# A change to a kernel

A Trainium2 kernel in Tile. Each change is traced through the code before it is run; then its result is given, and at the end why.

## The inputs

From the reference program:

~~~python
D_MODEL = 1024
BATCH = 1
SEQ = 512
DEPTH = 2
DEC_BATCH = 8
DEC_SEQ = 4
PAST_LEN = 4096
PAGE_SIZE = 128
HEAD_DIM = 64
N_HEADS = D_MODEL // HEAD_DIM
N_KV_HEADS = 4
Q_PER_KV = N_HEADS // N_KV_HEADS
WINDOW = 128
BLOCK = 128
C_CONV = D_MODEL
CONV_K = 31
D_FF = 2816
D_Q = N_HEADS * HEAD_DIM
D_KV = N_KV_HEADS * HEAD_DIM
D_IN = D_Q + 2 * D_KV + 2 * C_CONV + 2 * D_MODEL
SPLITS = (D_Q, D_Q + D_KV, D_Q + 2 * D_KV, D_Q + 2 * D_KV + 2 * C_CONV)
ALPHA = (2 * DEPTH) ** 0.25
BETA = (8 * DEPTH) ** -0.25
LN_EPS = 1e-5
ATTN_SCALE = HEAD_DIM ** -0.5
NEG_INF = -1e30
kernel_name = "hybrid_swa_sink_conformer_conv_deepnorm_step"
_drawn_inputs = setup_inputs
def setup_inputs(seed: int = 0) -> dict:
    key = jax.random.key(seed)
    ks = jax.random.split(key, 32)
    f32 = jnp.float32
    def w(k, shape, fan_in, scale=1.0):
        return jax.random.normal(k, shape, f32) * (fan_in ** -0.5) * scale
    def gain(k, shape):
        return 1.0 + 0.01 * jax.random.normal(k, shape, f32)
    def bias(k, shape):
        return 0.01 * jax.random.normal(k, shape, f32)
    L = DEPTH
    return {
        "x_prompt": jax.random.normal(ks[0], (BATCH, SEQ, D_MODEL), f32),
        "x_sample": jax.random.normal(ks[1], (DEC_BATCH, DEC_SEQ, D_MODEL), f32),
        "cache_k": jax.random.normal(ks[2], (L, DEC_BATCH, WINDOW, N_KV_HEADS, HEAD_DIM), f32),
        "cache_v": jax.random.normal(ks[3], (L, DEC_BATCH, WINDOW, N_KV_HEADS, HEAD_DIM), f32),
        "state_conv": 0.5 * jax.random.normal(ks[4], (L, DEC_BATCH, CONV_K - 1, C_CONV), f32),
        "ffn1_up": w(ks[5], (L, D_MODEL, 2 * D_FF), D_MODEL),
        "ffn1_down": w(ks[6], (L, D_FF, D_MODEL), D_FF, BETA),
        "ln1_g": gain(ks[7], (L, D_MODEL)),
        "ln1_b": bias(ks[8], (L, D_MODEL)),
        "w_in": w(ks[9], (L, D_MODEL, D_IN), D_MODEL),
        "b_in": bias(ks[10], (L, D_IN)),
        "attn_sinks": 0.5 * jax.random.normal(ks[11], (L, N_HEADS), f32),
        "conv_dw_w": w(ks[12], (L, CONV_K, C_CONV), CONV_K),
        "conv_dw_b": bias(ks[13], (L, C_CONV)),
        "conv_ln_g": gain(ks[14], (L, C_CONV)),
        "conv_ln_b": bias(ks[15], (L, C_CONV)),
        "w_attn_out": w(ks[16], (L, D_Q, D_MODEL), D_Q),
        "w_conv_out": w(ks[17], (L, C_CONV, D_MODEL), C_CONV),
        "w_out": w(ks[18], (L, D_MODEL, D_MODEL), D_MODEL, BETA),
        "ln2_g": gain(ks[19], (L, D_MODEL)),
        "ln2_b": bias(ks[20], (L, D_MODEL)),
        "ffn2_up": w(ks[21], (L, D_MODEL, 2 * D_FF), D_MODEL),
        "ffn2_down": w(ks[22], (L, D_FF, D_MODEL), D_FF, BETA),
        "ln3_g": gain(ks[23], (L, D_MODEL)),
        "ln3_b": bias(ks[24], (L, D_MODEL)),
    }
def setup_inputs(seed=0):
    import zlib
    import numpy as np
    out = dict(_drawn_inputs(seed))
    spreads = {}
    factors = {'ln1_g': 4.092,
     'ln1_b': 3.926,
     'b_in': 5.143,
     'attn_sinks': 33.612,
     'conv_dw_b': 8.0,
     'conv_ln_g': 64.0,
     'conv_ln_b': 64.0,
     'ln2_g': 4.087,
     'ln2_b': 11.07,
     'ln3_g': 11.314,
     'ln3_b': 11.963}
    for name, (base, spread) in spreads.items():
        noise = np.random.default_rng([zlib.crc32(name.encode()), seed]).standard_normal(out[name].shape)
        drawn = base * np.exp(spread * noise) if base else spread * noise
        out[name] = __import__('jax').numpy.asarray(drawn.astype(out[name].dtype))
    for name, factor in factors.items():
        out[name] = (out[name] * factor).astype(out[name].dtype)
    return out
~~~

## The kernel

This version passes the check below. Parts that the changes do not touch are left out, as marked.

~~~python
from collections import deque
from contextlib import ExitStack
import numpy as np
import concourse.bass as bass
import concourse.tile as tile
from concourse import mybir
from concourse._compat import with_exitstack
from concourse.masks import make_identity
F32 = mybir.dt.float32
F32R = mybir.dt.float32r
BF16 = mybir.dt.bfloat16
I32 = mybir.dt.int32
AF = mybir.ActivationFunctionType
ALU = mybir.AluOpType
DM = 1024
SEQ = 512
DEPTH = 2
DB = 8
DS = 4
NS = DB * DS
NT = SEQ + NS
HT = NT // 2
HD = 64
NH = 16
NKV = 4
WIN = 128
KC = 31
DFF = 2816
DQ = NH * HD
DKV = NKV * HD
ALPHA = (2 * DEPTH) ** 0.25
EPS = 1e-5
BIG = 2.0 ** 110
O_K = DQ
O_V = DQ + DKV
O_U = DQ + 2 * DKV
O_UG = O_U + DM
O_GA = O_U + 2 * DM
O_GC = O_GA + DM
V_LN1G, V_LN1B, V_BIN, V_CB, V_CG, V_CBETA, V_LN2G, V_LN2B, V_LN3G, V_LN3B = (
    0, 8, 16, 60, 68, 76, 84, 92, 100, 108)
NVEC = 116
NKS = DB * WIN + NS
GROUPS = (3, 3, 3, 2)
QB = 4
QT = HT // QB
RS_SEED, RS_A, RS_B = 0x5F1FFFF9, 2.38924456, 0.703952253
SL = 7
SLOPES = (2.0 ** (-8.0 * np.arange(1, NH + 1) / NH)).astype(np.float32)
def shape_constants():
    import ml_dtypes
    r = np.arange(128)[:, None]
    c = np.arange(256)[None, :]
    dist = 128 + r - c
    nd = np.where((dist >= 0) & (dist <= WIN), -dist, -BIG).astype(np.float32)
    sb = np.full((128, NKS), -BIG, np.float32)
    p = np.arange(128)
    b, j = (p % NS) // DS, p % DS
    for q in range(128):
        for cc in range(WIN):
            if cc >= j[q]:
                sb[q, b[q] * WIN + cc] = -(WIN + j[q] - cc)
        for i in range(DS):
            if i <= j[q]:
                sb[q, DB * WIN + b[q] * DS + i] = -(j[q] - i)
    qs = np.zeros((128, 8), np.float32)
    ns = np.zeros((128, 4), np.float32)
    for u in range(2):
        for t in range(4):
            for par in range(2):
                s = np.float64(SLOPES[8 * u + 4 * par + t])
                qs[par * 64:(par + 1) * 64, 4 * u + t] = HD ** -0.5 / s
    for n in range(4):
        for t in range(4):
            ns[t * NS:(t + 1) * NS, n] = -SLOPES[4 * n + t]
    bf = ml_dtypes.bfloat16
    return {"c_nd": nd.astype(bf), "c_sb": sb.astype(bf), "c_qs": qs, "c_ns": ns}
class Ker:
    def __init__(self, ctx, tc, a):
        self.tc, self.nc, self.a = tc, tc.nc, a
        pool = lambda n, b, **k: ctx.enter_context(tc.tile_pool(name=n, bufs=b, **k))
        self.cp = pool("cp", 1)
        self.wp = pool("wp", 2)
        self.fp = pool("fp", 6)
        self.sp = pool("sp", 4)
        self.pp = pool("pp", 36)
        self.mp = pool("mp", 4)
        self.ps2 = pool("ps2", 3, space=bass.MemoryType.PSUM)
        self.ps1 = pool("ps1", 2, space=bass.MemoryType.PSUM)
        self.n = 0
        self.bg = deque()
        self.te = self.tv = 0.0
        self.later = deque()
        self.last = {}
    def nm(self, s):
        self.n += 1
        return f"{s}{self.n}"
    def pair(self, dt=F32):
        return self.pp.tile([128, 2, NT], dt, tag="pair", name=self.nm("pr"))
    def f1(self, dt=F32, shape=None):
        return self.fp.tile(shape or [128, 2, HT], dt, tag="f1", name=self.nm("f"))
    def st(self, dt=F32):
        return self.sp.tile([128, HT], dt, tag="st", name=self.nm("st"))
    def att(self, shape, dt=F32):
        return self.pp.tile(shape, dt, tag="pair", name=self.nm("at"))
    def sm(self, dt=F32):
        return self.mp.tile([128, 4], dt, tag="sm", name=self.nm("sm"))
    def p2(self, shape=None):
        return self.ps2.tile(shape or [128, 2, 512], F32, tag="ps2", name=self.nm("pa"))
    def p1(self, shape=None):
        return self.ps1.tile(shape or [128, 512], F32, tag="ps1", name=self.nm("pb"))
    def pump(self, k=None):
        while self.bg and (self.tv + 1.2 <= self.te if k is None else k > 0):
            self.bg.popleft()()
            self.tv += 1.2
            k = None if k is None else k - 1
    def plan(self):
        a, out = self.a, []
        def std(key, w, c0, r0=0, kk=8):
            def load(dst, w=w):
                src = w[r0:r0 + kk * 128, c0:c0 + 256].rearrange("(k p) c -> p k c", p=128)
                return self.nc.sync.dma_start(dst, src)
            out.append((key, kk, load))
        def qpiece(key, w, u, t0):
            def load(dst):
                d = dst.rearrange("p k (t b e) -> p k t b e", t=2, b=2)
                for tt in range(2):
                    src = w[:, 512 * u + 64 * (t0 + tt):512 * u + 512].rearrange("(k p) c -> p k c", p=128)
                    for ab in range(2):
                        self.nc.sync.dma_start(d[:, :, tt, ab, :], src[:, :, 256 * ab:256 * ab + 64])
            out.append((key, 8, load))
        def opiece(key, w, c0):
            def load(dst):
                for ab in range(2):
                    src = w[:, c0:c0 + 256].rearrange("(u b t e) c -> e b u t c", u=2, b=2, t=4)
                    for u in range(2):
                        self.nc.sync.dma_start(dst[64 * ab:64 * ab + 64, 4 * u:4 * u + 4, :], src[:, ab, u])
            out.append((key, 8, load))
        def ffn(l, f):
            up, dn = a[f + "_up"][l], a[f + "_down"][l]
            for key in self.ffn_order():
                if key[0] == "dn":
                    g, p = key[1:]
                    std((l, f) + key, dn, p * 256, r0=g * 768, kk=2 * GROUPS[g])
                else:
                    std((l, f) + key, up, (DFF if key[0] == "u" else 0) + key[1] * 256)
# ... lines 147 to 166 left out
    def ffn_order(self):
        o = []
        for g, n in enumerate(GROUPS):
            for i in range(n):
                o += [("a", 3 * g + i), ("u", 3 * g + i)]
                if i == 0 and g > 0:
                    o += [("dn", g - 1, p) for p in range(4)]
        o += [("dn", len(GROUPS) - 1, p) for p in range(4)]
        return o
    def mix_order(self):
        o = [("k", 0), ("ug", 0), ("ua", 0), ("v", 0), ("q", 0), ("q", 1), ("ug", 1), ("ua", 1),
             ("q", 2), ("q", 3), ("ug", 2), ("ua", 2), ("ug", 3), ("ua", 3)]
        for p in range(4):
            o += [("ga", p), ("ao", p)]
        for kind in ("gc", "co", "wo"):
            o += [(kind, p) for p in range(4)]
        return o
    def prep(self, pin=False, first=False):
# ... lines 185 to 187 left out
        raw = self.wp.tile([128, 8, 256], F32, tag="raw", name=self.nm("raw"))
# ... lines 189 to 192 left out
        for k in range(0, kk, 4):
            n = min(4, kk - k)
            src = raw[:, k:k + n, :]
            wh = self.pp.tile([128, 4, 256], F32R, tag="pair", name=self.nm("wh"))
            wl = self.pp.tile([128, 4, 256], F32R, tag="pair", name=self.nm("wl"))
# ... lines 198 to 203 left out
    def after(self, ins, key):
        if key in self.last:
            self.tc.add_manual_dep(
                ins.ins, self.last[key].ins.name,
                mybir.DependencyInfo(mybir.DependencyClass.NoSync, mybir.DependencyReason.DATA), reason=key)
    def ahead(self, n):
        while self.loaded < min(self.pi + n, len(self.pieces)):
            self.prep(True)
    def W(self, *key, la=2):
        while self.loaded < min(self.pi + la, len(self.pieces)):
            self.prep()
        k, ms, kk = self.ready.popleft()
        assert k == key, (k, key)
        self.pi += 1
        return ms, kk
    def unit(self, w, xs, hf):
        ms, kk = w
        ps = self.p2()
# ... lines 222 to 237 left out
    def split(self, hi, lo, src):
        ins = self.nc.scalar.copy(hi, src)
        self.nc.vector.tensor_tensor(lo, src, hi.bitcast(F32), op=ALU.subtract)
        return ins
    def ln_sum(self, acc, Y, hf, p):
        hs = slice(hf * HT, (hf + 1) * HT)
        if p:
            a = acc[0][:, :, hs]
            self.nc.vector.tensor_tensor(a, Y[0][:, :, hs] if p == 1 else a, Y[p][:, :, hs], op=ALU.add)
    def ln_fin(self, acc, Y, hf, emit):
# ... lines 248 to 265 left out
        def scale():
# ... lines 267 to 272 left out
            new = lambda: self.sp.tile([128, QB], F32, tag="nw", name=self.nm("nw"))[:QT]
# ... lines 274 to 300 left out
    def ln_out(self, X, l, vg, vb, func=AF.Identity):
        vec = self.vec[l]
        def emit(p, y, hs):
            xf = self.f1()
            for m in range(2):
                c = 2 * p + m
                self.nc.scalar.activation(xf[:, m], y[:, m, hs], func,
                                          scale=vec[:, vg + c:vg + c + 1], bias=vec[:, vb + c:vb + c + 1])
            xh, xl = X[p]
            self.split(xh[:, :, hs], xl[:, :, hs], xf)
        return emit
    def hl(self):
        return self.pair(F32R), self.pair(F32R)
    def residual(self, X):
        Y = []
        for xh, xl in X:
            y = self.pair()
            self.nc.scalar.mul(y, xh.bitcast(F32), ALPHA)
            self.nc.vector.scalar_tensor_tensor(y, xl.bitcast(F32), ALPHA, y, op0=ALU.mult, op1=ALU.add)
            Y.append(y)
        return Y
    def ffn(self, l, f, X, vg, vb, last):
        nc = self.nc
        H = {}
        Y = []
        def silu(w, hf):
            ps = self.unit(w, X, hf)
            sa = self.f1()
            self.last["up"] = nc.scalar.activation(sa, ps, AF.Silu)
            return sa
        def gated(w, h, hf, sa):
            hs = slice(hf * HT, (hf + 1) * HT)
            ps = self.unit(w, X, hf)
            nc.vector.tensor_tensor(sa, ps, sa, op=ALU.mult)
            self.split(h[0][:, :, hs], h[1][:, :, hs], sa)
        def new_h(g):
            h = self.hl()
            H.setdefault(g, []).append(h)
            return h
        def up(g, i):
            j = 3 * g + i
            w = self.W(l, f, "a", j, la=3 if j < 9 else 2)
            sa = [silu(w, hf) for hf in range(2)]
            w = self.W(l, f, "u", j, la=3 if j < 9 else 2)
            h = new_h(g)
            for hf in range(2):
                gated(w, h, hf, sa[hf])
        def up_first():
            ws = [self.W(l, f, k, j, la=4 - 2 * j - (k == "u")) for j in range(2) for k in ("a", "u")]
            hs = [new_h(0) for j in range(2)]
            for hf in range(2):
                for j in range(2):
                    gated(ws[2 * j + 1], hs[j], hf, silu(ws[2 * j], hf))
        def down_unit(w, g, p, hf):
            hs = slice(hf * HT, (hf + 1) * HT)
            ps = self.unit(w, H[g], hf)
            nc.vector.scalar_tensor_tensor(Y[p][:, :, hs], ps, 0.5, Y[p][:, :, hs], op0=ALU.mult, op1=ALU.add)
        def down(g):
            for p in range(4):
                w = self.W(l, f, "dn", g, p)
                for hf in range(2):
                    down_unit(w, g, p, hf)
            del H[g]
# ... lines 364 to 380 left out
        def pre(hf):
            sa = silu(wa, hf)
            if hf == 0:
                self.ahead(4)
                ws.extend(self.W(l, f, "dn", 3, p, la=1) for p in range(4))
            gated(wu, h, hf, sa)
            if hf == 1:
                self.ahead(2)
        return self.tail(lambda p, hf: down_unit(ws[p], 3, p, hf), 0, Y, None if last else X, l, vg, vb, pre)
    def flush(self):
        while self.later:
            self.later.popleft()()
    def tail(self, un, first, Y, XN, l, vg, vb, pre=None):
        emit = self.final_out(l, vg, vb) if XN is None else self.ln_out(XN, l, vg, vb)
        acc = self.pair(), self.pair()
# ... lines 396 to 417 left out
    def final_out(self, l, vg, vb):
        vec = self.vec[l]
        def emit(p, y, hs):
            for m in range(2):
                c = 2 * p + m
                self.nc.scalar.activation(y[:, m, hs], y[:, m, hs], AF.Identity,
                                          scale=vec[:, vg + c:vg + c + 1], bias=vec[:, vb + c:vb + c + 1])
        return emit
# ... lines 426 to 438 left out
    def setup(self):
        nc, a, cp = self.nc, self.a, self.cp
        t = lambda s, d, n: cp.tile(s, d, tag=n, name=n)
        self.ident = t([128, 128], F32, "ident")
        make_identity(nc, self.ident)
        self.ones = t([128, 128], F32, "ones")
        nc.vector.memset(self.ones, 1.0 / DM)
        X = [self.hl() for _ in range(4)]
        xin = []
        for b in range(5):
            n = 128 if b < 4 else NS
            xi = self.att([128, 8, 128])
            src = a["x_prompt"][0, b * 128:(b + 1) * 128, :] if b < 4 else \
                a["x_sample"].rearrange("b j d -> (b j) d")
            dma = nc.sync.dma_start(xi[:n].rearrange("p c d -> p (c d)"), src)
            if b:
                self.tc.keep_in_program_order(dma)
            xin.append(xi)
            if b == 2:
                self.prep(first=True)
        for b in range(5):
            n = 128 if b < 4 else NS
            ps = self.p2([128, 8, 128])
            for c in range(8):
                nc.tensor.transpose(ps[:, c, :n], xin[b][:n, c, :], self.ident[:n, :n])
            for p in range(4):
                xh, xl = X[p]
                sl = slice(b * 128, b * 128 + n)
                self.split(xh[:, :, sl], xl[:, :, sl], ps[:, 2 * p:2 * p + 2, :n])
        return X
    def setup2(self):
        nc, a, cp = self.nc, self.a, self.cp
        t = lambda s, d, n: cp.tile(s, d, tag=n, name=n)
        self.nd = t([128, 256], BF16, "nd")
        self.sb = t([128, NKS], BF16, "sb")
        self.qs = t([128, 8], F32, "qs")
        self.ns = t([128, 4], F32, "ns")
        for dst, s in ((self.nd, "c_nd"), (self.sb, "c_sb"), (self.qs, "c_qs"), (self.ns, "c_ns")):
            nc.gpsimd.dma_start(dst, a[s])
        self.vec, self.cw, self.nsk, self.nsks, self.bv = [], [], [], [], []
    def setup_layer(self, l):
        nc, a, cp = self.nc, self.a, self.cp
        t = lambda s, d, n: cp.tile(s, d, tag=n, name=self.nm(n))
        rows = self.f1(shape=[128, 128])
        for o, nme in ((V_LN1G, "ln1_g"), (V_LN1B, "ln1_b"), (V_CB, "conv_dw_b"), (V_CG, "conv_ln_g"),
                       (V_CBETA, "conv_ln_b"), (V_LN2G, "ln2_g"), (V_LN2B, "ln2_b"),
                       (V_LN3G, "ln3_g"), (V_LN3B, "ln3_b")):
            nc.gpsimd.dma_start(rows[o:o + 8, :], a[nme][l].rearrange("(c p) -> c p", p=128))
        bq = a["b_in"][l, 0:DQ].rearrange("(u b t e) -> b u t e", u=2, b=2, t=4)
        for ab in range(2):
            for u in range(2):
                o = V_BIN + 4 * u
                nc.gpsimd.dma_start(rows[o:o + 4, 64 * ab:64 * ab + 64], bq[ab, u])
        nc.gpsimd.dma_start(rows[V_BIN + 8:V_BIN + 44, :],
                            a["b_in"][l, DQ:].rearrange("(c p) -> c p", p=128))
        ps = self.p1()
        nc.tensor.transpose(ps[:, :NVEC], rows[:NVEC, :], self.ident[:NVEC, :NVEC])
        vec = t([128, NVEC], F32, f"vec{l}")
        nc.vector.tensor_copy(vec, ps[:, :NVEC])
        cw = t([128, KC * 8], F32, "cw")
        wr = a["conv_dw_w"][l].rearrange("k (c p) -> (k c) p", p=128)
        ps = self.p1()
        for h in range(2):
            rows = self.f1(shape=[128, 128])
            nc.gpsimd.dma_start(rows[:124, :], wr[124 * h:124 * h + 124, :])
            nc.tensor.transpose(ps[:, 124 * h:124 * h + 124], rows[:124, :], self.ident[:124, :124])
        self.after(nc.vector.tensor_copy(cw, ps[:, :248]), "cw")
        nsk = t([128, NH], F32, f"nsk{l}")
        nc.gpsimd.dma_start(nsk, a["attn_sinks"][l:l + 1, :].to_broadcast([128, NH]))
        nc.vector.tensor_scalar_mul(nsk, nsk, -1.0)
        nsks = t([128, 4], F32, f"nsks{l}")
        sk4 = a["attn_sinks"][l].rearrange("(n t) -> t n", t=4)
        for tt in range(4):
            nc.gpsimd.dma_start(nsks[tt * NS:(tt + 1) * NS, :], sk4[tt:tt + 1, :].to_broadcast([NS, 4]))
        nc.vector.tensor_scalar_mul(nsks, nsks, -1.0)
        bv = t([128, DKV], F32, "bv")
        self.after(nc.gpsimd.dma_start(bv, a["b_in"][l:l + 1, O_V:O_V + DKV].to_broadcast([128, DKV])), "bv")
        self.vec.append(vec)
        self.cw.append(cw)
        self.nsk.append(nsk)
        self.nsks.append(nsks)
        self.bv.append(bv)
    def shift_caches(self, l):
        nc, a = self.nc, self.a
        go = lambda dst, src: self.after(nc.gpsimd.dma_start(dst, src), "up")
        nk, nv, ncv = a["new_k_sample"], a["new_v_sample"], a["new_conv_sample"]
        go(nk[l, :, 0:WIN - DS].rearrange("b w h d -> b (w h d)"),
                            a["cache_k"][l, :, DS:WIN].rearrange("b w h d -> b (w h d)"))
        go(nv[l, :, 0:WIN - DS].rearrange("b w h d -> b (w h d)"),
                            a["cache_v"][l, :, DS:WIN].rearrange("b w h d -> b (w h d)"))
        go(ncv[l, :, 0:KC - 1 - DS].rearrange("b w c -> b (w c)"),
                            a["state_conv"][l, :, DS:KC - 1].rearrange("b w c -> b (w c)"))
    def mix(self, l, X):
        nc, a = self.nc, self.a
        vec, cw = self.vec[l], self.cw[l]
        bin_ = lambda c: vec[:, V_BIN + c:V_BIN + c + 1]
        sl = lambda hf: slice(hf * HT, (hf + 1) * HT)
        PB = SEQ - HT
        kf = self.cp.tile([128, 2, HT], F32, tag="kf", name=self.nm("kf"))
        kh, kl = self.hl()
        wk = self.W(l, "k", 0)
        def k_unit(hf):
            ps = self.unit(wk, X, hf)
            kk = kf if hf else self.f1()
            for m in range(2):
                nc.scalar.activation(kk[:, m], ps[:, m], AF.Identity, bias=bin_(8 + m))
            self.split(kh[:, :, sl(hf)], kl[:, :, sl(hf)], kk)
        U, C = {}, {}
        uo = self.cp.tile([128, 8, KC - 1 + NS], F32, tag="uo", name=self.nm("uo"))
        def glu(p):
            u = self.pp.tile([128, 2, KC - 1 + SEQ], F32, tag="pair", name=self.nm("u"))
            se = self.f1(shape=[128, 2, DB, KC - 1 + DS])
            sg = {}
            st = {}
            sn = self.f1(shape=[128, 2, 256])
            def state_load():
                nc.gpsimd.memset(u[:, :, 0:KC - 1], 0.0)
                rows = a["state_conv"][l, :, :, p * 256:(p + 1) * 256].rearrange("(g b) w c -> g (b w) c", g=2)
                for g in range(2):
                    nc.sync.dma_start(sn[:120, g, :], rows[g])
            def state():
                ps = self.p1()
                for m in range(2):
                    for g in range(2):
                        o = (2 * m + g) * 120
                        nc.tensor.transpose(ps[:, o:o + 120], sn[:120, g, m * 128:(m + 1) * 128],
                                            self.ident[:120, :120])
                nc.scalar.copy(se[:, :, :, 0:KC - 1],
                               ps[:, :480].rearrange("p (m b w) -> p m b w", m=2, b=DB))
            def g_unit(hf):
                if hf == 0:
                    state_load()
                    st["wg"] = self.W(l, "ug", p)
                ps = self.unit(st["wg"], X, hf)
                sg[hf] = self.f1()
                for m in range(2):
                    c = 20 + 2 * p + m
                    nc.scalar.activation(sg[hf][:, m], ps[:, m], AF.Sigmoid, bias=bin_(c))
# ... lines 577 to 603 left out
                def tap(k):
                    def go():
                        for m in range(2):
                            c = 2 * p + m
                            self.last["cw"] = nc.vector.scalar_tensor_tensor(
                                cc[:, m, 0:SEQ], u[:, m, k:k + SEQ], cw[:, 8 * k + c:8 * k + c + 1],
                                cc[:, m, 0:SEQ], op0=ALU.mult, op1=ALU.add)
                    return go
# ... lines 612 to 627 left out
        vx = self.cp.tile([128, 5, NKV, HD], F32, tag="vx", name=self.nm("vx"))
        def values():
            ms, _ = self.W(l, "v", 0)
            for b in range(5):
                n = 128 if b < 4 else NS
                ps = self.p1()
                ts = slice(b * 128, b * 128 + n)
                for k in range(8):
                    xh, xl = X[k // 2]
                    h, lo = xh[:, k % 2, ts], xl[:, k % 2, ts]
                    wh, wl = ms[k // 4][0][:, k % 4, :], ms[k // 4][1][:, k % 4, :]
                    nc.tensor.matmul(ps[:n, :DKV], lhsT=h, rhs=wh, start=k == 0, stop=False)
                    nc.tensor.matmul(ps[:n, :DKV], lhsT=lo, rhs=wh, start=False, stop=False)
                    nc.tensor.matmul(ps[:n, :DKV], lhsT=h, rhs=wl, start=False, stop=k == 7)
                self.te += 2.6
                self.tv += 1.0
                v = vx[:n, b].rearrange("p n e -> p (n e)")
                self.last["bv"] = nc.vector.tensor_tensor(v, ps[:n, :DKV], self.bv[l][:n], op=ALU.add)
                if b == 3:
                    nc.gpsimd.dma_start(a["new_v_prompt"][l, 0].rearrange("w h d -> w (h d)"), v)
                if b == 4:
                    nv = a["new_v_sample"][l, :, WIN - DS:].rearrange("b j h d -> b j (h d)")
                    for s in range(DB):
                        nc.gpsimd.dma_start(nv[s], v[s * DS:(s + 1) * DS, :])
        def key_out():
            ps = self.p1()
            ko = self.f1(shape=[128, 2, DKV])
            for u in range(2):
                nc.tensor.transpose(ps[:, u * 128:(u + 1) * 128], kf[:, u, PB - 128:PB], self.ident)
            for u in range(2):
                nc.tensor.transpose(ps[:NS, 256 + u * 128:256 + (u + 1) * 128], kf[:, u, PB:], self.ident)
            nc.scalar.copy(ko[:, 0], ps[:, 0:256])
            nc.scalar.copy(ko[:NS, 1], ps[:NS, 256:512])
            nc.gpsimd.dma_start(a["new_k_prompt"][l, 0].rearrange("w h d -> w (h d)"), ko[:, 0])
            nk = a["new_k_sample"][l, :, WIN - DS:].rearrange("b j h d -> b j (h d)")
            for s in range(DB):
                nc.gpsimd.dma_start(nk[s], ko[s * DS:(s + 1) * DS, 1])
        qb = self.cp.tile([128, 8], F32, tag="qb", name=self.nm("qb"))
        nc.vector.tensor_tensor(qb, vec[:, V_BIN:V_BIN + 8], self.qs, op=ALU.mult)
        Q = {}
        qsn = self.cp.tile([128, 2, 4, NS], F32, tag="qsn", name=self.nm("qsn"))
        def q_unit(i, hf):
            if hf == 0:
                Q[i] = self.hl() + (self.W(l, "q", i),)
            qh, ql, w = Q[i]
            ps = self.unit(w, X, hf)
            qf = self.f1()
            for m in range(2):
                c = 2 * i + m
                nc.scalar.activation(qf[:, m], ps[:, m], AF.Identity, scale=self.qs[:, c:c + 1], bias=qb[:, c:c + 1])
            self.split(qh[:, :, sl(hf)], ql[:, :, sl(hf)], qf)
            if hf == 1:
                nc.gpsimd.tensor_copy(qsn[:, i // 2, 2 * (i % 2):2 * (i % 2) + 2, :], qf[:, :, PB:])
        AT = {}
        def attn(u, par, b):
            box = {}
            return [lambda: a_score(u, par, b, box), lambda: a_turn(u, par, b, box), lambda: a_value(u, par, b, box)]
        def a_score(u, par, b, box):
            n = 2 * u + par
            pr = slice(64 * par, 64 * par + 64)
            if (u, 0) not in AT:
                AT[u, 0], AT[u, 1] = self.pair(), self.pair()
            s = self.p2([128, 4, 256])
            k0 = max(0, b - 1) * 128
            for t in range(4):
                qh, ql, _ = Q[2 * u + t // 2]
                qs_ = slice(b * 128, b * 128 + 128)
                lh, ll = qh[pr, t % 2, qs_], ql[pr, t % 2, qs_]
                rh, rl = kh[pr, u, k0:k0 + 256], kl[pr, u, k0:k0 + 256]
                nc.tensor.matmul(s[:, t, :], lhsT=lh, rhs=rh, start=t % 2 == 0, stop=False, skip_group_check=True)
                nc.tensor.matmul(s[:, t, :], lhsT=ll, rhs=rh, start=False, stop=False, skip_group_check=True)
                nc.tensor.matmul(s[:, t, :], lhsT=lh, rhs=rl, start=False, stop=True, skip_group_check=True)
            nk = 256 if b else 128
            P = self.att([128, 4, 257])
            negm, den = self.sm(), self.sm()
            nc.gpsimd.tensor_copy(P[:, :, nk:nk + 1], self.nsk[l][:, 4 * n:4 * n + 4].unsqueeze(2))
            for t in range(4):
                h = 4 * n + t
                nc.vector.tensor_tensor_reduce(
                    out=P[:, t, :nk], in0=s[:, t, :nk], in1=self.nd[:, 256 - nk:], scale=-float(SLOPES[h]),
                    scalar=self.nsk[l][:, h:h + 1], op0=ALU.add, op1=ALU.min, accum_out=negm[:, t:t + 1])
            for t in range(4):
                nc.scalar.activation(P[:, t, :nk + 1], P[:, t, :nk + 1], AF.Exp, scale=-1.0,
                                     bias=negm[:, t:t + 1], accum_out=den[:, t:t + 1])
            nc.vector.reciprocal(den, den)
            for t in range(4):
                nc.scalar.mul(P[:, t, :nk], P[:, t, :nk], den[:, t:t + 1])
            box["P"] = P
            self.te += 1.3
            self.tv += 1.5
        def a_turn(u, par, b, box):
            P, nb = box["P"], 2 if b else 1
            box["PT"] = []
            for kb in range(nb):
                pt = self.p1()
                for t in range(4):
                    nc.tensor.transpose(pt[:, t * 128:(t + 1) * 128], P[:, t, kb * 128:(kb + 1) * 128], self.ident)
                PT = self.att([128, 512])
                nc.scalar.copy(PT, pt)
                box["PT"].append(PT)
            self.te += 0.45 * nb
        def a_value(u, par, b, box):
            n, nb = 2 * u + par, 2 if b else 1
            pr = slice(64 * par, 64 * par + 64)
            po = self.p1()
            for kb in range(nb):
                PT = box["PT"][kb]
                vb = b - nb + 1 + kb
                nc.tensor.matmul(po[:HD], lhsT=vx[:, vb, n], rhs=PT, start=kb == 0, stop=kb == nb - 1)
            for i in range(2):
                nc.scalar.copy(AT[u, i][pr, :, b * 128:(b + 1) * 128],
                               po[:HD, 256 * i:256 * i + 256].rearrange("p (t q) -> p t q", t=2))
            self.te += 0.85 * nb
        KT, VC = {}, {}
        def s_load(u):
            kn = self.att([128, DB, 128])
            nc.sync.dma_start(kn, a["cache_k"][l].rearrange("b w h d -> w b (h d)")[:, :, u * 128:(u + 1) * 128])
            kt = self.att([128, NKS])
            ps = self.p2([128, 8, 128])
            for b in range(DB):
                nc.tensor.transpose(ps[:, b, :], kn[:, b, :], self.ident)
            nc.vector.tensor_copy(kt[:, 0:512], ps[:, 0:4].rearrange("p b k -> p (b k)"))
            nc.scalar.copy(kt[:, 512:1024], ps[:, 4:8].rearrange("p b k -> p (b k)"))
            nc.gpsimd.tensor_copy(kt[:, 1024:], kf[:, u, PB:])
            KT[u] = kt
        def s_attn(u, par):
            box = {}
            return [lambda: s_score(u, par, box), lambda: s_turn(u, par, box), lambda: s_value(u, par, box)]
        def s_score(u, par, box):
            n = 2 * u + par
            pr = slice(64 * par, 64 * par + 64)
            kt = KT[u]
            vc = self.f1(shape=[128, DB, HD])
            nc.sync.dma_start(vc, a["cache_v"][l].rearrange("b w h d -> w b h d")[:, :, n, :])
            q = qsn[pr, u].rearrange("p t s -> p (t s)")
            sa, sb_ = self.p2(), self.p1()
            third = NKS // 3
            outs = [sa[:, 0, :third], sa[:, 1, :third], sb_[:, :third]]
            S = self.att([128, NKS + 1])
            mins = self.sm()
            nc.gpsimd.tensor_copy(S[:, NKS:], self.nsks[l][:, n:n + 1])
            for i in range(3):
                nc.tensor.matmul(outs[i], lhsT=q, rhs=kt[pr, i * third:(i + 1) * third], start=True, stop=True)
                nc.vector.tensor_tensor_reduce(
                    out=S[:, i * third:(i + 1) * third], in0=outs[i], in1=self.sb[:, i * third:(i + 1) * third],
                    scale=self.ns[:, n:n + 1], scalar=self.nsks[l][:, n:n + 1] if i == 0 else mins[:, i - 1:i],
                    op0=ALU.add, op1=ALU.min, accum_out=mins[:, i:i + 1])
            den = self.sm()
            nc.scalar.activation(S, S, AF.Exp, scale=-1.0, bias=mins[:, 2:3], accum_out=den[:, 0:1])
            nc.vector.reciprocal(den[:, 1:2], den[:, 0:1])
            nc.scalar.mul(S[:, :NKS], S[:, :NKS], den[:, 1:2])
            box["S"], box["vc"] = S, vc
            self.te += 1.9
            self.tv += 1.5
        def s_turn(u, par, box):
            S = box["S"]
            pa, pb = self.p2([128, 8, 128]), self.p1()
            PT = self.att([128, 8, 128])
            pn = self.st()
            for b in range(DB):
                nc.tensor.transpose(pa[:, b, :], S[:, b * 128:(b + 1) * 128], self.ident)
            nc.tensor.transpose(pb[:NS, :128], S[:, 1024:NKS], self.ident)
            nc.scalar.copy(PT[:, 0:4], pa[:, 0:4])
            nc.vector.tensor_copy(PT[:, 4:8], pa[:, 4:8])
            nc.scalar.copy(pn[:NS, :128], pb[:NS, :128])
            box["PT"], box["pn"] = PT, pn
            self.te += 1.0
            self.tv += 0.6
        def s_value(u, par, box):
            n = 2 * u + par
            pr = slice(64 * par, 64 * par + 64)
            PT, pn, vc = box["PT"], box["pn"], box["vc"]
            po = self.p1()
            for b in range(DB):
                nc.tensor.matmul(po[:HD, :128], lhsT=vc[:, b], rhs=PT[:, b, :],
                                 start=b == 0, stop=False)
            nc.tensor.matmul(po[:HD, :128], lhsT=vx[:NS, 4, n], rhs=pn[:NS, :128],
                             start=False, stop=True)
            for i in range(2):
                nc.scalar.copy(AT[u, i][pr, :, SEQ:],
                               po[:HD, 64 * i:64 * i + 64].rearrange("p (t q) -> p t q", t=2))
        self.te = self.tv = 0.0
        g0, g1, g2, g3 = (glu(p) for p in range(4))
        k_unit(0)
        g0[0]()
        g0[2]()
        k_unit(1)
# ... lines 815 to 817 left out
        key_out()
        self.pump()
        qs = [lambda i=i, hf=hf: q_unit(i, hf) for i in range(4) for hf in range(2)]
        for q in qs[:4]:
            q()
            self.pump()
        G = {}
        def gate(kind, p, hf, c0):
            if hf == 0:
                G[kind, p] = self.W(l, kind, p), {}
            w, sg = G[kind, p]
            ps = self.unit(w, X, hf)
            self.tv -= 0.7
            for m in range(2):
                if kind == "gc":
                    if (hf, m) == (0, 0):
                        GC[p] = self.pair()
                    o = GC[p][:, m, sl(hf)]
                else:
                    if m == 0:
                        sg[hf] = self.f1()
                    o = sg[hf][:, m]
                nc.scalar.activation(o, ps[:, m], AF.Sigmoid, bias=bin_(c0 + 2 * p + m))
        GC = {}
        ga = [lambda p=p, hf=hf: gate("ga", p, hf, 28) for p in range(4) for hf in range(2)]
        units = []
        for u in range(2):
            units += [attn(u, par, b) for par in range(2) for b in range(4)]
            units += [s_attn(u, par) for par in range(2)]
        fill = deque(g1 + qs[4:] + g2 + g3 + ga[:2])
        units[0][0]()
        for i, un in enumerate(units):
            if i + 1 < len(units):
                if (i + 1) % 10 == SL:
                    s_load((i + 1) // 10)
                units[i + 1][0]()
                self.pump()
            un[1]()
            self.pump()
            if fill and (i < 19):
                fill.popleft()()
            self.pump()
            un[2]()
            self.pump()
        assert not fill
        po = self.p2([128, 8, 128])
        for c in range(8):
            nc.tensor.transpose(po[:KC - 1 + NS, c, :], uo[:, c, :], self.ident)
        us = self.att([128, 8, 128])
        nc.scalar.copy(us[:KC - 1 + NS], po[:KC - 1 + NS])
        usf = us.rearrange("p c d -> p (c d)")
        nc.gpsimd.dma_start(a["new_conv_prompt"][l, 0], usf[0:KC - 1, :])
        for s in range(DB):
            nc.gpsimd.dma_start(a["new_conv_sample"][l, s, KC - 1 - DS:, :],
                                usf[KC - 1 + s * DS:KC - 1 + (s + 1) * DS, :])
        AH = []
        for u in range(2):
            for i in range(2):
                h, lo = self.hl()
                self.split(h, lo, AT[u, i])
                AH.append((h, lo))
        M = []
        for p in range(4):
# ... lines 881 to 883 left out
            sg = G["ga", p][1]
            self.pump()
            wo = self.W(l, "ao", p)
            M.append(self.pair())
            for hf in range(2):
                ps = self.unit(wo, AH, hf)
                nc.vector.tensor_tensor(M[p][:, :, sl(hf)], ps, sg[hf], op=ALU.mult)
                self.pump()
        self.pump(1000)
        cl = [C[p] for p in range(4)]
        def c_out(p, y, hs):
            for m in range(2):
                c = 2 * p + m
                nc.scalar.activation(y[:, m, hs], y[:, m, hs], AF.Silu, scale=vec[:, V_CG + c:V_CG + c + 1],
                                     bias=vec[:, V_CBETA + c:V_CBETA + c + 1])
        acc = self.pair(), self.pair()
# ... lines 900 to 907 left out
        Y = []
        CH = []
# ... lines 910 to 915 left out
        MH = []
# ... lines 917 to 925 left out
        W = {}
        def un(p, hf):
            if p not in W:
                W[p] = self.W(l, "wo", p)
            ps = self.unit(W[p], MH, hf)
            nc.vector.tensor_tensor(Y[p][:, :, sl(hf)], ps, Y[p][:, :, sl(hf)], op=ALU.add)
        XN = [self.hl() for _ in range(4)]
        return self.tail(un, 1, Y, XN, l, V_LN2G, V_LN2B)
@with_exitstack
def hybrid_step(ctx: ExitStack, tc: tile.TileContext, aps):
    k = Ker(ctx, tc, aps)
    k.plan()
    X = k.setup()
    for l in range(DEPTH):
        X = k.ffn(l, "ffn1", X, V_LN1G, V_LN1B, False)
        X = k.mix(l, X)
        X = k.ffn(l, "ffn2", X, V_LN3G, V_LN3B, l == DEPTH - 1)
_INS = ["x_prompt", "x_sample", "cache_k", "cache_v", "state_conv", "ffn1_up", "ffn1_down", "ln1_g", "ln1_b",
        "w_in", "b_in", "attn_sinks", "conv_dw_w", "conv_dw_b", "conv_ln_g", "conv_ln_b", "w_attn_out",
        "w_conv_out", "w_out", "ln2_g", "ln2_b", "ffn2_up", "ffn2_down", "ln3_g", "ln3_b"]
_OUTS = [("y_prompt", (1, SEQ, DM)), ("y_sample", (DB, DS, DM)),
# ... lines 947 to 949 left out
def kernel(**inputs):
# ... lines 951 to 955 left out
    for name, v in named:
        arrays[f"in_{name}_dram"] = v
        aps[name] = nc.dram_tensor(f"in_{name}_dram", v.shape, mybir.dt.from_np(v.dtype), kind="ExternalInput").ap()
    for name, shape in _OUTS:
        aps[name] = nc.dram_tensor(f"out_{name}_dram", shape, F32, kind="ExternalOutput").ap()
# ... lines 961 to 965 left out
~~~

## The check

Each version is built for the chip and then run in the instruction-level simulator with its race detector on. The run must end, and the outputs must be finite and agree with the reference within bounds. A version can fail by a data race, a semaphore race, a deadlock, NaN or inf, wrong values, a read of memory that it has not written, or a refusal by the build. The simulator fills memory that was never written with NaN and refuses most reads of bytes that still belong to an earlier tile. Tile gives a tile its slot at its first write; tiles of one tag take their slots in the order in which the code first writes them, while other ready work may be reordered; a deadlock over slots is found when the kernel is built.

## Change 1, to the kernel above

~~~diff
--- before.py
+++ after.py
@@ -40,12 +40,13 @@
 V_LN1G, V_LN1B, V_BIN, V_CB, V_CG, V_CBETA, V_LN2G, V_LN2B, V_LN3G, V_LN3B = (
     0, 8, 16, 60, 68, 76, 84, 92, 100, 108)
 NVEC = 116
-NKS = DB * WIN + NS
+NKS = WIN + NS
 GROUPS = (3, 3, 3, 2)
 QB = 4
 QT = HT // QB
 RS_SEED, RS_A, RS_B = 0x5F1FFFF9, 2.38924456, 0.703952253
-SL = 7
+SAT = (6, 7, 9, 11, 12, 14)
+FAT = (8, 14)
 SLOPES = (2.0 ** (-8.0 * np.arange(1, NH + 1) / NH)).astype(np.float32)
 def shape_constants():
     import ml_dtypes
@@ -55,26 +56,24 @@
     nd = np.where((dist >= 0) & (dist <= WIN), -dist, -BIG).astype(np.float32)
     sb = np.full((128, NKS), -BIG, np.float32)
     p = np.arange(128)
-    b, j = (p % NS) // DS, p % DS
+    b, t, j = p // (4 * DS), p // DS % 4, p % DS
     for q in range(128):
-        for cc in range(WIN):
-            if cc >= j[q]:
-                sb[q, b[q] * WIN + cc] = -(WIN + j[q] - cc)
-        for i in range(DS):
-            if i <= j[q]:
-                sb[q, DB * WIN + b[q] * DS + i] = -(j[q] - i)
+        for cc in range(j[q], WIN):
+            sb[q, cc] = -(WIN + j[q] - cc)
+        for i in range(j[q] + 1):
+            sb[q, WIN + b[q] * DS + i] = -(j[q] - i)
     qs = np.zeros((128, 8), np.float32)
     ns = np.zeros((128, 4), np.float32)
     for u in range(2):
-        for t in range(4):
+        for h in range(4):
             for par in range(2):
-                s = np.float64(SLOPES[8 * u + 4 * par + t])
-                qs[par * 64:(par + 1) * 64, 4 * u + t] = HD ** -0.5 / s
+                s = np.float64(SLOPES[8 * u + 4 * par + h])
+                qs[par * 64:(par + 1) * 64, 4 * u + h] = HD ** -0.5 / s
     for n in range(4):
-        for t in range(4):
-            ns[t * NS:(t + 1) * NS, n] = -SLOPES[4 * n + t]
+        ns[:, n] = -SLOPES[4 * n + t]
+    sel = -(np.arange(4)[:, None] == t[None, :]).astype(np.float32)
     bf = ml_dtypes.bfloat16
-    return {"c_nd": nd.astype(bf), "c_sb": sb.astype(bf), "c_qs": qs, "c_ns": ns}
+    return {"c_nd": nd.astype(bf), "c_sb": sb.astype(bf), "c_qs": qs, "c_ns": ns, "c_sel": sel}
 class Ker:
     def __init__(self, ctx, tc, a):
         self.tc, self.nc, self.a = tc, tc.nc, a
@@ -473,7 +472,11 @@
         self.sb = t([128, NKS], BF16, "sb")
         self.qs = t([128, 8], F32, "qs")
         self.ns = t([128, 4], F32, "ns")
-        for dst, s in ((self.nd, "c_nd"), (self.sb, "c_sb"), (self.qs, "c_qs"), (self.ns, "c_ns")):
+        self.sel = t([4, 128], F32, "sel")
+        self.qsn = t([128, 2, 2, DB, 4 * DS], F32, "qsn")
+        nc.gpsimd.memset(self.qsn, 0.0)
+        for dst, s in ((self.nd, "c_nd"), (self.sb, "c_sb"), (self.qs, "c_qs"), (self.ns, "c_ns"),
+                       (self.sel, "c_sel")):
             nc.gpsimd.dma_start(dst, a[s])
         self.vec, self.cw, self.nsk, self.nsks, self.bv = [], [], [], [], []
     def setup_layer(self, l):
@@ -507,10 +510,11 @@
         nc.gpsimd.dma_start(nsk, a["attn_sinks"][l:l + 1, :].to_broadcast([128, NH]))
         nc.vector.tensor_scalar_mul(nsk, nsk, -1.0)
         nsks = t([128, 4], F32, f"nsks{l}")
-        sk4 = a["attn_sinks"][l].rearrange("(n t) -> t n", t=4)
-        for tt in range(4):
-            nc.gpsimd.dma_start(nsks[tt * NS:(tt + 1) * NS, :], sk4[tt:tt + 1, :].to_broadcast([NS, 4]))
-        nc.vector.tensor_scalar_mul(nsks, nsks, -1.0)
+        sk4 = self.sp.tile([128, QB], F32, tag="nw", name=self.nm("nw"))
+        nc.gpsimd.dma_start(sk4[:4], a["attn_sinks"][l].rearrange("(n t) -> t n", t=4))
+        ps = self.p1()
+        nc.tensor.matmul(ps[:, :4], lhsT=self.sel, rhs=sk4[:4], start=True, stop=True)
+        nc.vector.tensor_copy(nsks, ps[:, :4])
         bv = t([128, DKV], F32, "bv")
         self.after(nc.gpsimd.dma_start(bv, a["b_in"][l:l + 1, O_V:O_V + DKV].to_broadcast([128, DKV])), "bv")
         self.vec.append(vec)
@@ -665,7 +669,7 @@
         qb = self.cp.tile([128, 8], F32, tag="qb", name=self.nm("qb"))
         nc.vector.tensor_tensor(qb, vec[:, V_BIN:V_BIN + 8], self.qs, op=ALU.mult)
         Q = {}
-        qsn = self.cp.tile([128, 2, 4, NS], F32, tag="qsn", name=self.nm("qsn"))
+        qsn = self.qsn
         def q_unit(i, hf):
             if hf == 0:
                 Q[i] = self.hl() + (self.W(l, "q", i),)
@@ -677,7 +681,12 @@
                 nc.scalar.activation(qf[:, m], ps[:, m], AF.Identity, scale=self.qs[:, c:c + 1], bias=qb[:, c:c + 1])
             self.split(qh[:, :, sl(hf)], ql[:, :, sl(hf)], qf)
             if hf == 1:
-                nc.gpsimd.tensor_copy(qsn[:, i // 2, 2 * (i % 2):2 * (i % 2) + 2, :], qf[:, :, PB:])
+                for par in range(2):
+                    pr = slice(64 * par, 64 * par + 64)
+                    t0 = 2 * (i % 2) * DS
+                    nc.gpsimd.tensor_copy(
+                        qsn[pr, i // 2, par, :, t0:t0 + 2 * DS].rearrange("p b (t j) -> p t b j", t=2),
+                        qf[pr, :, PB:].rearrange("p t (b j) -> p t b j", b=DB))
         AT = {}
         def attn(u, par, b):
             box = {}
@@ -738,74 +747,82 @@
                 nc.scalar.copy(AT[u, i][pr, :, b * 128:(b + 1) * 128],
                                po[:HD, 256 * i:256 * i + 256].rearrange("p (t q) -> p t q", t=2))
             self.te += 0.85 * nb
-        KT, VC = {}, {}
+        KT, VC, SA = {}, {}, {}
         def s_load(u):
             kn = self.att([128, DB, 128])
-            nc.sync.dma_start(kn, a["cache_k"][l].rearrange("b w h d -> w b (h d)")[:, :, u * 128:(u + 1) * 128])
-            kt = self.att([128, NKS])
+            us_ = slice(u * 128, (u + 1) * 128)
+            nc.sync.dma_start(kn, a["cache_k"][l].rearrange("b w h d -> w b (h d)")[:, :, us_])
+            kt = KT[u] = self.att([128, DB, 128])
             ps = self.p2([128, 8, 128])
             for b in range(DB):
                 nc.tensor.transpose(ps[:, b, :], kn[:, b, :], self.ident)
-            nc.vector.tensor_copy(kt[:, 0:512], ps[:, 0:4].rearrange("p b k -> p (b k)"))
-            nc.scalar.copy(kt[:, 512:1024], ps[:, 4:8].rearrange("p b k -> p (b k)"))
-            nc.gpsimd.tensor_copy(kt[:, 1024:], kf[:, u, PB:])
-            KT[u] = kt
-        def s_attn(u, par):
-            box = {}
-            return [lambda: s_score(u, par, box), lambda: s_turn(u, par, box), lambda: s_value(u, par, box)]
-        def s_score(u, par, box):
-            n = 2 * u + par
-            pr = slice(64 * par, 64 * par + 64)
-            kt = KT[u]
-            vc = self.f1(shape=[128, DB, HD])
-            nc.sync.dma_start(vc, a["cache_v"][l].rearrange("b w h d -> w b h d")[:, :, n, :])
-            q = qsn[pr, u].rearrange("p t s -> p (t s)")
-            sa, sb_ = self.p2(), self.p1()
-            third = NKS // 3
-            outs = [sa[:, 0, :third], sa[:, 1, :third], sb_[:, :third]]
-            S = self.att([128, NKS + 1])
-            mins = self.sm()
-            nc.gpsimd.tensor_copy(S[:, NKS:], self.nsks[l][:, n:n + 1])
-            for i in range(3):
-                nc.tensor.matmul(outs[i], lhsT=q, rhs=kt[pr, i * third:(i + 1) * third], start=True, stop=True)
+            nc.vector.tensor_copy(kt[:, 0:4], ps[:, 0:4])
+            nc.scalar.copy(kt[:, 4:8], ps[:, 4:8])
+            VC[u] = self.att([128, DB, 128])
+            nc.sync.dma_start(VC[u], a["cache_v"][l].rearrange("b w h d -> w b (h d)")[:, :, us_])
+            self.te += 0.9
+        def s_old():
+            ps = self.p1([128, 2, 2, DB, 4 * DS])
+            for u in range(2):
+                for b in range(DB):
+                    nc.tensor.matmul(ps[:, u, :, b, :], lhsT=KT[u][:, b, :], rhs=qsn[:, u, :, b, :],
+                                     start=True, stop=True)
+            st = SA["st"] = self.f1(shape=[128, 4, 128])
+            nc.scalar.copy(st.rearrange("p n q -> p (n q)"), ps.rearrange("p u r b x -> p (u r b x)"))
+            self.te += 1.0
+        def s_score():
+            ps = self.p2()
+            s = lambda n, o, w: ps[:, n // 2, (n % 2) * NKS + o:(n % 2) * NKS + o + w]
+            for n in range(4):
+                nc.tensor.transpose(s(n, 0, WIN), SA["st"][:, n, :], self.ident)
+            for n in range(4):
+                u, pr = n // 2, slice(64 * (n % 2), 64 * (n % 2) + 64)
+                nc.tensor.matmul(s(n, WIN, NS), lhsT=qsn[pr, u, n % 2].rearrange("p b x -> p (b x)"),
+                                 rhs=kf[pr, u, PB:], start=True, stop=True)
+            P = SA["P"] = self.att([128, 4, NKS + 1])
+            mins, den = self.sm(), self.sm()
+            nc.gpsimd.tensor_copy(P[:, :, NKS:], self.nsks[l].unsqueeze(2))
+            for n in range(4):
                 nc.vector.tensor_tensor_reduce(
-                    out=S[:, i * third:(i + 1) * third], in0=outs[i], in1=self.sb[:, i * third:(i + 1) * third],
-                    scale=self.ns[:, n:n + 1], scalar=self.nsks[l][:, n:n + 1] if i == 0 else mins[:, i - 1:i],
-                    op0=ALU.add, op1=ALU.min, accum_out=mins[:, i:i + 1])
-            den = self.sm()
-            nc.scalar.activation(S, S, AF.Exp, scale=-1.0, bias=mins[:, 2:3], accum_out=den[:, 0:1])
-            nc.vector.reciprocal(den[:, 1:2], den[:, 0:1])
-            nc.scalar.mul(S[:, :NKS], S[:, :NKS], den[:, 1:2])
-            box["S"], box["vc"] = S, vc
-            self.te += 1.9
-            self.tv += 1.5
-        def s_turn(u, par, box):
-            S = box["S"]
-            pa, pb = self.p2([128, 8, 128]), self.p1()
-            PT = self.att([128, 8, 128])
-            pn = self.st()
-            for b in range(DB):
-                nc.tensor.transpose(pa[:, b, :], S[:, b * 128:(b + 1) * 128], self.ident)
-            nc.tensor.transpose(pb[:NS, :128], S[:, 1024:NKS], self.ident)
-            nc.scalar.copy(PT[:, 0:4], pa[:, 0:4])
-            nc.vector.tensor_copy(PT[:, 4:8], pa[:, 4:8])
-            nc.scalar.copy(pn[:NS, :128], pb[:NS, :128])
-            box["PT"], box["pn"] = PT, pn
-            self.te += 1.0
+                    out=P[:, n, :NKS], in0=s(n, 0, NKS), in1=self.sb, scale=self.ns[:, n:n + 1],
+                    scalar=self.nsks[l][:, n:n + 1], op0=ALU.add, op1=ALU.min, accum_out=mins[:, n:n + 1])
+            for n in range(4):
+                nc.scalar.activation(P[:, n], P[:, n], AF.Exp, scale=-1.0, bias=mins[:, n:n + 1],
+                                     accum_out=den[:, n:n + 1])
+            nc.vector.reciprocal(den, den)
+            for n in range(4):
+                nc.scalar.mul(P[:, n, :NKS], P[:, n, :NKS], den[:, n:n + 1])
+            self.te += 0.7
+            self.tv += 1.2
+        def s_turn():
+            P, ps = SA["P"], self.p2()
+            for n in range(4):
+                q = slice(n * 128, n * 128 + 128)
+                nc.tensor.transpose(ps[:, 0, q], P[:, n, :WIN], self.ident)
+                nc.tensor.transpose(ps[:NS, 1, q], P[:, n, WIN:NKS], self.ident)
+            PT, pn = self.f1(shape=[128, 2, 2, DB, 4 * DS]), self.f1(shape=[128, 512])
+            nc.scalar.copy(PT.rearrange("p u r b x -> p (u r b x)"), ps[:, 0])
+            nc.vector.tensor_copy(pn[:NS], ps[:NS, 1])
+            SA["PT"], SA["pn"] = PT, pn
+            self.te += 0.9
             self.tv += 0.6
-        def s_value(u, par, box):
-            n = 2 * u + par
-            pr = slice(64 * par, 64 * par + 64)
-            PT, pn, vc = box["PT"], box["pn"], box["vc"]
-            po = self.p1()
-            for b in range(DB):
-                nc.tensor.matmul(po[:HD, :128], lhsT=vc[:, b], rhs=PT[:, b, :],
-                                 start=b == 0, stop=False)
-            nc.tensor.matmul(po[:HD, :128], lhsT=vx[:NS, 4, n], rhs=pn[:NS, :128],
-                             start=False, stop=True)
-            for i in range(2):
-                nc.scalar.copy(AT[u, i][pr, :, SEQ:],
-                               po[:HD, 64 * i:64 * i + 64].rearrange("p (t q) -> p t q", t=2))
+        def s_value():
+            PT, pn = SA["PT"], SA["pn"]
+            ps = self.p2()
+            for u in range(2):
+                nc.tensor.matmul(ps[:, u, :256], lhsT=vx[:NS, 4, 2 * u:2 * u + 2].rearrange("p n e -> p (n e)"),
+                                 rhs=pn[:NS, 256 * u:256 * u + 256], start=True, stop=False)
+                o = ps[:, u, :256].rearrange("p (r b x) -> p r b x", r=2, b=DB)
+                for b in range(DB):
+                    nc.tensor.matmul(o[:, :, b, :], lhsT=VC[u][:, b, :], rhs=PT[:, u, :, b, :],
+                                     start=False, stop=b == DB - 1)
+            for n in range(4):
+                u, pr = n // 2, slice(64 * (n % 2), 64 * (n % 2) + 64)
+                o = ps[pr, u, (n % 2) * 128:(n % 2) * 128 + 128].rearrange("p (b t j) -> p t b j", b=DB, t=4)
+                for i in range(2):
+                    nc.scalar.copy(AT[u, i][pr, :, SEQ:].rearrange("p t (b j) -> p t b j", b=DB),
+                                   o[:, 2 * i:2 * i + 2])
+            self.te += 2.0
         self.te = self.tv = 0.0
         g0, g1, g2, g3 = (glu(p) for p in range(4))
         k_unit(0)
@@ -840,23 +857,25 @@
                 nc.scalar.activation(o, ps[:, m], AF.Sigmoid, bias=bin_(c0 + 2 * p + m))
         GC = {}
         ga = [lambda p=p, hf=hf: gate("ga", p, hf, 28) for p in range(4) for hf in range(2)]
-        units = []
-        for u in range(2):
-            units += [attn(u, par, b) for par in range(2) for b in range(4)]
-            units += [s_attn(u, par) for par in range(2)]
+        units = [attn(u, par, b) for u in range(2) for par in range(2) for b in range(4)]
         fill = deque(g1 + qs[4:] + g2 + g3 + ga[:2])
+        at = dict(zip(SAT, (lambda: s_load(0), lambda: s_load(1), s_old, s_score, s_turn, s_value)))
         units[0][0]()
         for i, un in enumerate(units):
             if i + 1 < len(units):
-                if (i + 1) % 10 == SL:
-                    s_load((i + 1) // 10)
                 units[i + 1][0]()
                 self.pump()
             un[1]()
             self.pump()
-            if fill and (i < 19):
+            if fill:
                 fill.popleft()()
             self.pump()
+            if i in at:
+                at[i]()
+                self.pump()
+            if fill and i in FAT:
+                fill.popleft()()
+                self.pump()
             un[2]()
             self.pump()
         assert not fill
~~~

### Trace

1. Hunks in order.
- `NKS` becomes 128+32 = 160; `SAT`, `FAT` replace `SL`.
- Constants: sample rows become (b, t, j); `c_sel` [4,128] is new.
- `setup2`: `sel`; a persistent `qsn` [128,2,2,8,16], zeroed on GpSimd.
- `setup_layer`: `nsks` comes from a matmul; `sk4` in tag "nw"; one more ps1 tile.
- `q_unit`: two GpSimd copies into `qsn`.
- `s_load`: `kn`, `kt`, `VC` (tag "pair"), ps2.
- `s_old`, `s_score`, `s_turn`, `s_value`: ps1, ps2, "f1", "sm", "pair", `AT`.
- Main loop: 16 units, `at`, extra fills.

2. Constants. Row q = 16b+4t+j: `p // 16`, `p // DS % 4`, `p % DS`. Row 37 gives b=2, t=1, j=1; `sb[37, 1..127]` runs from -128 to -2, new keys at columns 136, 137. The head loop is renamed `h`, so `t` remains the array for `ns` and `sel`. `kernel` is partly left out, so how `c_sel` reaches `a` is not shown.

3. `nsks`. `sk4[t, n]` = sink[4n+t]; out[q, n] = sum over t' of `sel[t', q]`·`sk4[t', n]` = -sink[4n+t(q)], the sign the removed `tensor_scalar_mul` gave. Only the DMA-written `sk4[:4]` is read, 16 descriptors of 4 bytes. Both operands start at partition 0, K=4. `sel` is loaded in `setup2`, which also creates the `self.vec` list that `setup_layer` appends to, so it is traced first.

4. `qsn`. In `qf[:, m]` of piece i, partition half par holds head 8u+4par+t with u=i//2, t=2(i%2)+m. i=0 writes columns 0..7 of each b, i=1 columns 8..15, i=2, 3 the same for u=1. Column index is 4t+j. Writes go only to `qsn[pr, u, par]`, so the other half keeps the memset zeros in both layers. The memset and the copies follow each other on GpSimd through one tile; the memset covers every byte later read, and Tile derives the waits from that tile's accesses.

5. Is `qsn` complete before `s_old` at i=9? `g0[0]()`, `g0[2]()` and `g_unit(hf)` point to four callables per glu: 4+4+4+4+2 = 18. The new loop pops 16 + 2 (`FAT`) = 18, which meets `assert not fill`; the old loop allowed 19. Pops 4..7 are `qs[4:]`, at i=4..7. `units[8][0]` at i=7 reads `Q[2]`, `Q[3]` columns 0..127, inside hf=0, written by i=6. `q_unit(3,1)` follows in trip 7, ahead of `units[10][0]` at i=9 (columns 128..383 of keys, queries 256..383) and ahead of `s_old`. The return of `glu` is left out; the count rests on those call sites.

6. `s_old`. `ps` holds 2·2·8·16 = 512 fp32, one bank. Trip (u=0,b=0) writes columns 0..15 and 128..143; (0,5) 80..95 and 208..223; (1,7) 368..383 and 496..511. All 512 columns are written once, each matmul with `start=True, stop=True`, so nothing accumulates. The Trainium skill, "PSUM — Partial Sum Buffer", states that a first matmul clears the bits of its bank but leaves the data, so earlier results survive. K=128 with the zero half picks head 2u+r. The output is [128,2,16] with a 128 stride, 32 columns, matching `rhs`; block n=2u+r lands in `st[:, n]` as (b, t, j).

7. `s_score`, layout. n=0: bank 0, columns 0..159; n=1: bank 0, 160..319; n=2, 3 the same in bank 1. Transposes fill 128 columns, matmuls 32, all read columns are written, and fp32 data from transposes outlives the later clears.

8. `s_score`, row tiles. Do two TensorE writes from different row tiles hit one bank? n=0 has `lhsT=qsn[0:64, 0, 0]`, `rhs=kf[0:64, 0, PB:]` into `ps[:, 0, 128:160]`. n=1 has `qsn[64:128, 0, 1]`, `kf[64:128, 0, PB:]` into `ps[:, 0, 288:320]`. Both have K=64, M=128, so all four quadrants of bank 0. The Trainium skill, "TensorE: Matmul & The Clock Gate", states that the row position follows the operands' start partition, here 0 and 64, and that matmuls on distinct row groups run concurrently, starting a few ns apart. The PSUM page states that different row tiles may not access one bank at once, that software must synchronise them, and that the error was measured from 4 fp32 columns; these write 32. The two matmuls are adjacent in the loop, touch disjoint bytes, and have all inputs ready, so no data dependency separates them. Tile gives two TensorE instructions queue order only. No printed line adds a wait. n=2 and n=3 repeat this in bank 1. By contrast `a_score` uses one `pr` for the whole tile `s`, and the removed `s_score` did too. This is a bank conflict.

9. Softmax. `P[:, n]` is 161 wide, sink column written by the GpSimd copy of [128,4,1]. `tensor_tensor_reduce` has one PSUM input. "sm" has 4 slots: `a_score` releases its two within the call, `s_score` takes two; no cycle.

10. `s_turn`. `ps[:, 0]` gets four 128-column blocks, `ps[:32, 1]` four more; all inputs start at partition 0. ScalarE reads bank 0, VectorE bank 1. `pn[:NS]` alone is written and read.

11. `s_value`. For u=0 the first matmul (K=32, `start=True`) writes columns 0..255 of bank 0 and sets their bits. b=0 adds to 0..15 and 128..143, b=7 to 112..127 and 240..255; u=1 uses bank 1. Same bytes, so these are ordered through `ps`, and all start at row 0. Only b=7 carries `stop`; the last flag has no effect on the chip. The diagonal blocks `ps[pr, u, (n%2)*128:...]` are copied; `AT[1, i]` exists from i=7.

12. Slots. "f1" (6 slots, 2176 B; new tiles 2048 B): `st` lives i=9..11, `PT`, `pn` i=12..14; `g3` pops at i=11..14, `ga` at 14 and 15, after which two `sg` remain. `se` and `sn` of each glu take slots at first write; their lifetimes are in left-out lines, so the peak cannot be formed. "pair" holds `KT`, `VC` (4 tiles, 4096 B each) from i=7 to 9, then two until 14, against `kt`, `S`, `PT` before. SBUF: `sb` shrinks 1792 B, `qsn` grows 1536 B, `sel` adds 512 B: small.

13. Weighing. Indices, masks and accumulation close. Slot pressure is open but shows no cycle in printed lines. The conflict of step 8 stands on any schedule that keeps the adjacent matmuls adjacent, first in layer 0 at i=11. The forecast is a PSUM bank conflict between row tiles in `s_score`.

Verdict before the run: it fails with a data race (chance of passing: 30 in 100).

### Result

The version failed with a data race.

~~~text
PsumBankConflict: PSUM bank conflict (core 0): PE WRITE(pa646_6695) and the earlier PE WRITE(pa646_6695) both use PSUM bank 2, partitions 0-31, and nothing orders them: the earlier instruction is PE instruction #4774 and engine PE is only synchronized with PE instructions through #4701. PSUM collision: two Tensor Engine matmuls from different row tiles (stationary operands at SBUF partitions 0 and 64, tiling mode 64x128) write the same PSUM bank quadrant (partitions 0-127 and 0-127) without ordering. The PE array runs different row tiles of one tiling mode concurrently; on trn2 this is NRT error 1004 (PSUM_COLLISION) at 4 or more fp32 columns per matmul and silently wrong sums at 1-2 columns.
Prior Instruction I-6700 :  PE Matmult out=[dt.float32@pa646_6695_set+128:[[1024, 128], [1, 32]]] in=[dt.float32@kf363_4128_set+240:[[544, 64], [1, 32]], dt.float32@qsn_662_set:[[512, 64], [1, 128]]] start_tensor_calc=True stop_tensor_calc=True tile_size=(64, 128) tile_position=(0, 0) 
Current Instruction I-6701 :  PE Matmult out=[dt.float32@pa646_6695_set+288:[[1024, 128], [1, 32]]] in=[dt.float32@kf363_4128_set+35056:[[544, 64], [1, 32]], dt.float32@qsn_662_set+32896:[[512, 64], [1, 128]]] start_tensor_calc=True stop_tensor_calc=True tile_size=(64, 128) tile_position=(64, 0) 
~~~

## Trying a fix

Step 8 found this fault: I-6700 reads `kf` and `qsn` from partition 0, I-6701 from 64, and they write columns 128 and 288 of `pa646`. A repair must put both on one row tile; `qsn`'s zero halves allow K=128, as `s_old` already does.

~~~diff
--- before.py
+++ after.py
@@ -777,7 +777,7 @@
                 nc.tensor.transpose(s(n, 0, WIN), SA["st"][:, n, :], self.ident)
             for n in range(4):
-                u, pr = n // 2, slice(64 * (n % 2), 64 * (n % 2) + 64)
-                nc.tensor.matmul(s(n, WIN, NS), lhsT=qsn[pr, u, n % 2].rearrange("p b x -> p (b x)"),
-                                 rhs=kf[pr, u, PB:], start=True, stop=True)
+                u = n // 2
+                nc.tensor.matmul(s(n, WIN, NS), lhsT=qsn[:, u, n % 2].rearrange("p b x -> p (b x)"),
+                                 rhs=kf[:, u, PB:], start=True, stop=True)
             P = SA["P"] = self.att([128, 4, NKS + 1])
             mins, den = self.sm(), self.sm()
~~~

All four new-key matmuls now use K=128 from partition 0, like the transposes before them, so no two row tiles share a bank. The added rows multiply memset zeros by finite keys, because `k_unit(1)` writes all 128 partitions of `kf`. No tile or slot is added. The remaining risk is a later fault that the stop hid, chiefly the partly covering accumulation in `s_value`; a pass is likely. Chance of passing: 84 in 100.

The patched version passed the check.

The run confirms the repair in the simulator, values included; the patched version was not run on a chip. The patch cures the fault: full-height operands put all four new-key matmuls on one row tile. It adds no wait, but multiplies zero rows. One PSUM tile per partition half would also separate them, so one row tile is not, as the try's "must" has it, the only repair; that form was not run.

## Why change 1 failed

The deciding rule comes from the Trainium skill, "PSUM — Partial Sum Buffer": two TensorE writes from different row tiles must not be in one bank quadrant at once, whatever columns they take. A chip would be harmed too, with error 1004 (not run). Before the change, each `a_score` or `s_score` call used a single `pr` and its own PSUM tiles, so no two row tiles met in one.

The trace in hindsight. Step 8 decided it, and it holds.

One step holds a false statement, and one a loose one:
- Step 12, "`qsn` grows 1536 B": it goes from 2·4·32·4 = 1024 B to 512·4 = 2048 B, so it grows by 1024 B.
- Step 11, "Same bytes, so these are ordered through `ps`", is loose, not false: each b matmul does overlap the first matmul's bytes, but Tile gives two TensorE writes to one bank queue order only. That is enough here because all start at row 0.

Steps 2 (`c_sel`), 5 (count of 18) and 12 (slot peak) rested on left-out lines. The patched version changes only the new-key matmul and the line that sets its indices, and it passes, so those doubts close. The n=2, n=3 repeat is removed by the same edit.

To carry over. When matmuls from different row tiles, such as 64-row operands from partitions 0 and 64, are packed into one PSUM tile, check that the index choosing the bank is the index choosing the partition half, that zero halves let both use all 128 rows, or that the second waits for the first to finish. Disjoint columns in one bank quadrant do not protect them.
